# A change to a kernel

A Trainium2 kernel in raw Bass. Each change is traced through the code before it is run; then its result is given, and at the end why.

## The inputs

From the reference program:

~~~python
D_MODEL = 1024
BATCH = 1
SEQ = 512
DEPTH = 2
GRID_W = 64
CTX_LEN = 256
N_HEADS = 8
QK_NOPE = 64
QK_ROPE = 32
V_HEAD = 64
Q_LORA = 384
KV_LORA = 256
W_ATTN_IN = Q_LORA + KV_LORA + QK_ROPE
ATTN_SCALE = 1.0 / math.sqrt(QK_NOPE + QK_ROPE)
Q_BLOCK = 128
ROPE_THETA = 10000.0
FOURIER_GROUPS = 6
FOURIER_GROUP_W = 64
W_FOURIER = FOURIER_GROUPS * FOURIER_GROUP_W
SSM_GROUP_W = 16
SSM_GROUPS = 24
SSM_STATE = 64
W_SSM = SSM_GROUPS * SSM_GROUP_W
W_IN = W_ATTN_IN + W_FOURIER + W_SSM
N_BRANCH = 3
D_FF = 4 * D_MODEL
EPS = 1e-6
kernel_name = "hybrid_mla_fnet_s5_prefix_block"
~~~

The reference program's inputs, by name, type and shape:

~~~text
x: float32 [1, 512, 1024]
c: float32 [1, 1024]
ctx: float32 [1, 256, 1024]
c_ctx: float32 [1024]
ada_w: float32 [2, 1024, 6144]
ada_b: float32 [2, 6144]
ln1: float32 [2, 1024]
ln2: float32 [2, 1024]
w_in: float32 [2, 1024, 1440]
q_norm: float32 [2, 384]
w_uq: float32 [2, 384, 768]
kv_norm: float32 [2, 256]
w_ukv: float32 [2, 256, 1024]
ssm_a_re: float32 [2, 2, 24, 64]
ssm_a_im: float32 [2, 2, 24, 64]
ssm_log_step: float32 [2, 2, 24]
ssm_b_re: float32 [2, 2, 24, 64, 16]
ssm_b_im: float32 [2, 2, 24, 64, 16]
ssm_c_re: float32 [2, 2, 24, 16, 64]
ssm_c_im: float32 [2, 2, 24, 16, 64]
ssm_d: float32 [2, 384]
w_glu: float32 [2, 384, 384]
b_glu: float32 [2, 384]
w_br_attn: float32 [2, 512, 1024]
w_br_fourier: float32 [2, 384, 1024]
w_br_ssm: float32 [2, 384, 1024]
w_gate: float32 [2, 1024, 3072]
b_gate: float32 [2, 3072]
w_out: float32 [2, 1024, 1024]
w_mlp1: float32 [2, 1024, 4096]
w_mlp2: float32 [2, 4096, 1024]
final_norm: float32 [1024]
~~~

## The kernel

This version passes the check below. Parts that the changes do not touch are left out, as marked.

~~~python
from contextlib import ExitStack
import numpy as np
import concourse.bass as bass
from concourse import mybir
F32 = mybir.dt.float32
F32R = mybir.dt.float32r
ALU = mybir.AluOpType
ACT = mybir.ActivationFunctionType
AXX = mybir.AxisListType.X
P = 128
D = 1024
KD = D // P
LAT, CTX = 512, 256
TOK = LAT + CTX
DEPTH = 2
# ... lines 16 to 35 left out
EPS = 1e-6
N_IN, N_GATES, N_BRANCH, N_OUT, QUARTERS = 12, 24, 10, 8, 4
N_PAIRS = 4
GATES, BRANCHES = N_IN, N_IN + N_GATES + N_PAIRS
OUTS = BRANCHES + N_BRANCH
MLP = OUTS + N_OUT
N_TILES = MLP + QUARTERS * 16
ENDS = (2, 5, 9)
TURN = (0, 3, 1, 2)
VALUES_PAIR = (2, 3)
def slots(l):
    before, between = 16, 5 - (l == 0)
    gates = [("gate", k) for k in range(3 - 2 * l, N_GATES)]
    return (gates[:before - 1] + [("y", i) for i in range(3)] + gates[before - 1:before - 1 + between]
# ... lines 50 to 55 stand in the diff
ADA_AFTER = {3: 2, 4: 3}
DOT_SLOTS, DOT_AHEAD = 2, 6
ROW5 = ADA_TILES - KD
ROW5_FIRST = ADA_TILES
IN_TABLES, OUT_TABLES = (24, 25, 27, 28, 30, 31), (40, 41, 43, 44, 46, 47)
DOT_KINDS = ((0, 0, ROW5, KD, 2), (1, 0, ROW5, KD, 7), (1, 1, 0, 2 * KD, 11), (0, 1, 0, ADA_TILES, 20))
VECTORS_AT = (2, 7, 19)
def dot_plan():
    items, c, t, free = [], None, 0, 0
    for col, layer, first, n, start in DOT_KINDS:
        if col != c:
            items.append(("vector", col, VECTORS_AT[sum(i[0] == "vector" for i in items)]))
            c = col
        t, free = max(t, start), 0 if start > t else free
# ... lines 70 to 99 left out
        self.sem, self.book, self.new = sem, book, {}
        self.n, self.body, self.first = 0, None, 0
    def mark(self, key, by=1):
        self.n += by
        self.new[key] = (self.n, self.body)
        return by
    def at(self, key, turn=0):
        n, body = self.book.get(key, (1, None))
        if body is not None:
            n = turn * self.book["loop", body] + n
        return n
# ... lines 111 to 117 left out
def build(nc, A, out, book):
    ctx = ExitStack()
    with ctx:
        BASE = 1152
        EXTRA, CONST = BASE, BASE + 15744
        RING = CONST + 8640
        HREG = RING + (RAW_SLOTS + 2 * W_SLOTS) * KD * P * 4
        REST = HREG + 2 * KD * TOK * 4
        def at(name, off, shape, dt=F32):
            return nc.alloc_sbuf_tensor_at(name, shape, dt, offset=off)
# ... lines 128 to 148 left out
        gain = const("gain", [P, DEPTH, 2, KD, 2])
# ... lines 150 to 162 left out
        raw = at("raw", RING, [P, RAW_SLOTS, KD * P])
        whi = at("whi", RING + RAW_SLOTS * 4096, [P, W_SLOTS, KD * P], F32R)
        wlo = at("wlo", RING + (RAW_SLOTS + W_SLOTS) * 4096, [P, W_SLOTS, KD * P], F32R)
# ... lines 166 to 238 left out
        s5 = [Tables(), Tables()]
        L0, L1 = s5
# ... lines 241 to 244 left out
        L0.b_in = rest("b_in0", 16896, [P, 2, GROUPS, GP])
# ... lines 246 to 255 left out
        L1.b_in = rest("b_in1", W + 5120, [P, 2, GROUPS, GP])
# ... lines 257 to 274 left out
        ps = ctx.enter_context(nc.psum_tensor("ps", [P, 4, 1024], F32))
# ... lines 276 to 293 left out
        ada_turned = signal("ada_turned")
        ada_ready = signal("ada_ready")
# ... lines 296 to 305 left out
        prep_loaded = signal("prep_loaded")
        prep_c_loaded = signal("prep_c_loaded")
        prep_act = signal("prep_act")
        prep_dve = signal("prep_dve")
# ... lines 310 to 326 left out
        lo_ready = signal("lo_ready")
# ... lines 328 to 416 left out
        def product(pe, p, w, kts, xh, xl, n, first, last):
            ins = None
            for i, (kw, kx) in enumerate(kts):
                for j, (ww, xx) in enumerate(((whi, xh), (whi, xl), (wlo, xh))):
# ... lines 421 to 425 left out
        def high_step(pe, p, w, k, n):
            for ww in (whi, wlo):
                for h, a, b in halves_of(n):
                    pe.matmul(bank(p, h, a, b), ww[:, w % W_SLOTS, k * P:(k + 1) * P], hh[:, k, a:b],
                              start=(k == 0 and ww is whi), stop=False)
        def low_step(pe, p, w, k, n):
            for h, a, b in halves_of(n):
                ins = pe.matmul(bank(p, h, a, b), whi[:, w % W_SLOTS, k * P:(k + 1) * P], hl[:, k, a:b],
# ... lines 434 to 489 left out
        def pe_end(pe, key, n, w, xh, xl):
            for h in range(2):
                a, b = h * (n // 2), (h + 1) * (n // 2)
                for k in range(FULL, KD):
# ... lines 494 to 502 left out
                    for i in range(KD):
                        for j, (ww, xx) in enumerate(((whi, xh), (whi, xl), (wlo, xh))):
# ... lines 505 to 514 left out
        def pe_start(pe, key, n, w):
            pe.wait_ge(x_add.sem, x_add.at(added(key, KD - 2, 1)))
            for h in range(2):
                a, b = h * (n // 2), (h + 1) * (n // 2)
                for k in range(KD):
                    pe.wait_ge(hi_ready.sem, hi_ready.at((*key, k, h)))
                    for i in range(3):
                        if h == 0 and k == 0:
                            wait_w(pe, w + i)
                        for ww in (whi, wlo):
                            pe.matmul(half_bank_of(i, n, h), ww[:, (w + i) % W_SLOTS, k * P:(k + 1) * P], hh[:, k, a:b],
                                      start=(k == 0 and ww is whi), stop=False)
                    pe.wait_ge(lo_ready.sem, lo_ready.at((*key, k, h)))
                    for i in range(3):
                        ins = pe.matmul(half_bank_of(i, n, h), whi[:, (w + i) % W_SLOTS, k * P:(k + 1) * P], hl[:, k, a:b],
# ... lines 530 to 558 left out
        def pe_first(pe, s):
            i, u = divmod(s, 4)
            sums = first_home(i)[0]
            if u == 0 and i >= 2:
                pe.wait_ge(ada_row.sem, ada_row.at(("first", i - 2)))
                pe.wait_ge(ada_ready.sem, ada_ready.at(("gain", 0, 0, 2 * (i - 2))))
            pe.wait_ge(ada_full[s].sem, ada_full[s].at(s))
            for k in range(2):
                for j in range(2):
                    r = 32 * (2 * k + j)
                    ins = pe.matmul(sums[r:r + 32], svec[:, 2 * u + k, :], ada_first[s][:, 512 * k + 256 * j:512 * k + 256 * j + 256],
                                    start=(u == 0), stop=(u == 3))
            ins.then_inc(ada_used.sem, ada_used.mark(("first", s)))
        def pe_first_turn(pe, i):
            _, rows, o = first_home(i)
            if i == 0:
                pe.wait_ge(ones_ready.sem, ones_ready.at("pick"))
            pe.wait_ge(ada_row.sem, ada_row.at(("first", i)))
            for q in range(2):
                ins = pe.matmul(o[:, q], rows[:, q * P:(q + 1) * P], pick_two[:, :, :], start=True, stop=True, skip_group_check=True)
            ins.then_inc(ada_turned.sem, ada_turned.mark(("first", i)))
        def act_first_rows(act, i):
            sums, rows, _ = first_home(i)
            act.wait_ge(ada_used.sem, ada_used.at(("first", 4 * i + 3)))
            if i >= 2:
                act.wait_ge(ada_turned.sem, ada_turned.at(("first", i - 2)))
            act.copy(rows, sums).then_inc(ada_row.sem, ada_row.mark(("first", i)))
        def dve_first(dve, i):
            o = first_home(i)[2]
            dve.wait_ge(ada_turned.sem, ada_turned.at(("first", i)))
            dve.tensor_tensor(ada[:, 0, 4 * i:4 * i + 4, :].rearrange("p (j q) c -> p q j c", q=2), o,
                              ada_b[:, 0, 4 * i:4 * i + 4].rearrange("p (j q) -> p q j", q=2).unsqueeze(3).to_broadcast(
                                  [P, 2, 2, 2]), ALU.add).then_inc(ada_ready.sem, ada_ready.mark(("first", i)))
            dve.wait_ge(ada_ready.sem, ada_ready.at(("first", i)))
# ... lines 593 to 614 left out
        def dve_ada(dve, i):
# ... lines 616 to 618 left out
            dve.tensor_tensor(ada[:, l, 8 * b:8 * b + 8, :].rearrange("p (j q) c -> p q j c", q=2), o,
                              ada_b[:, l, 8 * b:8 * b + 8].rearrange("p (j q) -> p q j", q=2).unsqueeze(3).to_broadcast(
                                  [P, 2, 4, 2]), ALU.add).then_inc(ada_ready.sem, ada_ready.mark(i))
            dve.wait_ge(ada_ready.sem, ada_ready.at(i))
# ... lines 623 to 630 left out
        def dve_dot(dve, i):
# ... lines 632 to 638 left out
            if l == 0 and c and at_ % 2:
                dve.wait_ge(dot_used.sem, dot_used.at(i))
                dve.tensor_tensor(ada[:, 0, at_ - 1:at_ + 1, :], ada[:, 0, at_ - 1:at_ + 1, :],
                                  ada_b[:, 0, at_ - 1:at_ + 1].unsqueeze(2).to_broadcast([P, 2, 2]), ALU.add).then_inc(
                                      ada_ready.sem, ada_ready.mark(("row", at_)))
        def dve_dots_done(dve):
# ... lines 645 to 648 left out
            dve.tensor_tensor(ada[:, 1, two:, 0], ada[:, 1, two:, 0], ada_b[:, 1, two:], ALU.add).then_inc(
                ada_ready.sem, ada_ready.mark("dots"))
            dve.wait_ge(ada_ready.sem, ada_ready.at("dots"))
# ... lines 652 to 655 left out
        def dve_gain(dve, l, w, k0, k1, n):
            r0 = ada_tile((1, 4)[w], k0)
            dve.scalar_tensor_tensor(gain[:, l, w, k0:k1, 0:n], ada[:, l, r0:r0 + k1 - k0, 0:n], 1.0,
                                     ln[:, l, w, k0:k1].unsqueeze(2).to_broadcast([P, k1 - k0, n]),
                                     ALU.add, ALU.mult).then_inc(ada_ready.sem, ada_ready.mark(("gain", l, w, k0)))
            dve.wait_ge(ada_ready.sem, ada_ready.at(("gain", l, w, k0)))
        def first_gain_constant(dve, i):
            k0 = 2 * i
            dve.scalar_tensor_tensor(gain[:, 0, 0, k0:k0 + 2], ada_b[:, 0, 4 * i + 2:4 * i + 4].unsqueeze(2).to_broadcast([P, 2, 2]),
                                     1.0, ln[:, 0, 0, k0:k0 + 2].unsqueeze(2).to_broadcast([P, 2, 2]),
                                     ALU.add, ALU.mult).then_inc(ada_ready.sem, ada_ready.mark(("constant", i)))
        def first_gain(dve, i):
            k0 = 2 * i
            o = first_home(i)[2][:, :, 1]
            g = gain[:, 0, 0, k0:k0 + 2, :]
            dve.tensor_tensor(o, o, ln[:, 0, 0, k0:k0 + 2].unsqueeze(2).to_broadcast([P, 2, 2]), ALU.mult).then_inc(
                ada_ready.sem, ada_ready.mark(("scaled", i)))
            dve.wait_ge(ada_ready.sem, ada_ready.at(("scaled", i)))
            dve.tensor_tensor(g, o, g, ALU.add).then_inc(ada_ready.sem, ada_ready.mark(("gain", 0, 0, k0)))
            dve.wait_ge(ada_ready.sem, ada_ready.at(("gain", 0, 0, k0)))
# ... lines 676 to 679 left out
        def pe_half(pe, l, h):
            c = h // 2
            pe.wait_ge(prep_dve.sem, prep_dve.at((l, "bin", c)))
            if h >= 2:
                pe.wait_ge(prep_act.sem, prep_act.at((l, "bin", h - 2)))
            for j in range(2):
                for ri in range(2):
                    ins = pe.transpose(half_bank(l, h)[:, (2 * j + ri) * P:(2 * j + ri + 1) * P],
                                       s5[l].bin[c % len(s5[l].bin)][:, ri, 2 * (h % 2) + j].rearrange("p s q -> p (s q)"), ident[:, :])
            ins.then_inc(prep_pe.sem, prep_pe.mark((l, "bin", h)))
        def pe_kernels(pe, l, c):
            pe.wait_ge(prep_dve.sem, prep_dve.at((l, "out", c)))
# ... lines 692 to 695 left out
            o, cz = kernel_bank(l, c), s5[l].cz[c % len(s5[l].cz)]
            for d in range(2):
                for ri in range(2):
                    for j in range(SG):
                        ins = pe.matmul(o[32 * j:32 * j + GP, 112 - 112 * d:240 - 112 * d], s5[l].bbz[:, d, ri, SG * c + j, :],
# ... lines 701 to 718 left out
        def act_kernels(act, l, c):
# ... lines 720 to 723 left out
            act.copy(s5[l].vsb[:, u, :], kernel_bank(l, c)).then_inc(prep_act.sem, prep_act.mark((l, "v", c)))
        def store_outputs(sp, l, c):
            u = c % len(s5[l].cz)
            sp.wait_ge(prep_dve.sem, prep_dve.at((l, "out", c)))
            sp.dma_start(cout_d[l].rearrange("p (r g s) -> p r g s", r=2, g=GROUPS)[:, :, SG * c:SG * c + SG, :],
                         s5[l].cz[u][:, :, :, 1:CH + 1, :].rearrange("p r g a b -> p r g (a b)")).then_inc(
                             c_stored[u].sem, c_stored[u].mark((l, c), 16))
        def store_kernels(sp, l, c):
            u = c % 2
            sp.wait_ge(prep_act.sem, prep_act.at((l, "v", c)))
            for j in range(SG):
                v = s5[l].vsb[32 * j:32 * j + GP, u, 0:P]
# ... lines 736 to 738 left out
        def exponents(act, l):
            step_sizes(act, l)
            magnitudes(act, l)
            sines(act, l)
        def small(l, i):
            return rates[:, i, :] if l == 0 and i < 3 else s5[l].abuf[:, i, :]
        def step_sizes(act, l):
            if l:
                act.wait_ge(prep_loaded.sem, prep_loaded.at(l))
            act.activation(small(l, 3), small(l, 2), ACT.Exp).then_inc(prep_act.sem, prep_act.mark((l, "dt")))
        def magnitudes(act, l):
            abuf = s5[l].abuf
            act.wait_ge(prep_dve.sem, prep_dve.at((l, "dta")))
            act.activation(abuf[:, 6, :], abuf[:, 4, :], ACT.Exp).then_inc(prep_act.sem, prep_act.mark((l, "mag")))
        def sines(act, l):
            abuf = s5[l].abuf
            act.wait_ge(prep_dve.sem, prep_dve.at((l, "angle")))
            act.activation(abuf[:, 8, :], abuf[:, 7, :], ACT.Sin)
            act.activation(abuf[:, 9, :], abuf[:, 7, :], ACT.Sin, scale=0.5).then_inc(
                prep_act.sem, prep_act.mark((l, "sin")))
        def pe_layer(pe, l):
            n, ncl = (TOK, NC) if l == 0 else (LAT, NCL)
            t0 = l * N_TILES
            full = [(k, k) for k in range(KD)]
            def tile(i, p):
                wait_w(pe, t0 + i)
                product(pe, p, t0 + i, full, hh, hl, TOK if i < 6 else n, True, True).then_inc(
                    w_used.sem, w_used.mark(t0 + i))
            def first_tiles(tiles, k):
                pe.wait_ge(hi_ready.sem, hi_ready.at((l, 1, k)))
                for i in tiles:
                    high_step(pe, i, t0 + i, k, TOK)
                pe.wait_ge(lo_ready.sem, lo_ready.at((l, 1, k)))
                for i in tiles:
                    ins = low_step(pe, i, t0 + i, k, TOK)
                    if k == KD - 1:
                        ins.then_inc(w_used.sem, w_used.mark(t0 + i))
# ... lines 776 to 793 left out
                    pe.wait_ge(bu_dve.sem, bu_dve.at((l, q - 2)))
                for ri in range(2):
                    for j in range(4):
                        g = 4 * q + j
                        ins = pe.matmul(ps[:, p, ri * 512 + j * NC:ri * 512 + (j + 1) * NC], bint[:, g, ri, :],
                                        us[:, g, :], start=True, stop=True)
                ins.then_inc(bu_done.sem, bu_done.mark((l, q)))
            if l == 0:
                for i in range(2):
                    wait_w(pe, i)
                    for h, a, b in halves_of(TOK):
                        pe.wait_ge(hi_ready.sem, hi_ready.at((0, 1, 0) if h else "piece"))
                        for ww in (whi, wlo):
                            pe.matmul(bank(i, h, a, b), ww[:, i, 0:P], hh[:, 0, a:b], start=(ww is whi), stop=False)
# ... lines 808 to 827 stand in the diff
                    first_tiles((2,), k)
                for k in range(6, KD):
                    first_tiles(range(3), k)
                tile(3, 3)
                pe.wait_ge(in_dve.sem, in_dve.at((0, 1)))
                tile(4, 1)
                pe.wait_ge(in_dve.sem, in_dve.at((0, 2)))
                tile(5, 2)
                pe.wait_ge(in_act.sem, in_act.at((0, 3)))
                halves(0)
                pe.wait_ge(in_dve.sem, in_dve.at((0, 0)))
                tile(6, 0)
                halves(1)
                pe.wait_ge(in_act.sem, in_act.at((0, 4)))
                tile(7, 1)
                halves(2)
# ... lines 844 to 875 left out
            else:
                pe_start(pe, (1, 1), TOK, t0)
# ... lines 878 to 934 left out
            def project(p, h2, block, xs, m, first, last):
                w = (t0 + pair_tile(h2)) % W_SLOTS
                hi, lo = (v[:, w, block * P:block * P + P] for v in (whi, wlo))
# ... lines 938 to 941 left out
            def project_q(h2, j, kts=range(KQ), p=None):
                if j == 0 and kts[0] == 0:
                    wait_w(pe, t0 + pair_tile(h2))
# ... lines 945 to 948 left out
                if kts[-1] == KQ - 1:
                    if j:
                        ins.then_inc(w_used.sem, w_used.mark(t0 + pair_tile(h2)))
# ... lines 952 to 977 left out
            for s, (what, k) in enumerate(order):
# ... lines 979 to 1008 left out
                elif what == "key":
                    wait_w(pe, t0 + pair_tile(0))
# ... lines 1011 to 1014 left out
            def branch(seq):
# ... lines 1016 to 1029 left out
                for i, (xh, xl, k) in enumerate(xs):
                    b = 10 * m + first + i
                    t = t0 + BRANCHES + b // 8
# ... lines 1033 to 1123 left out
            w = t0 + OUTS
# ... lines 1125 to 1139 left out
            base = t0 + MLP
# ... lines 1141 to 1171 left out
                            pe_kernels(pe, 1, c)
            if l == 0:
                pe.wait_ge(dot_used.sem, dot_used.at(len(DOT_ITEMS) - 1))
                pe.wait_ge(prep_act.sem, prep_act.at((1, "v", S5_PARTS - 1)))
            pe_end(pe, (l + 1, 1), n, base + QUARTERS * 16 - 4, midh, midl)
        block = ctx.enter_context(nc.Block())
        @block.tensor
        def _(pe):
            pe.wait_ge(ones_ready.sem, ones_ready.at(1))
            pe.wait_ge(silu_ready.sem, silu_ready.at(0))
            for s in range(2):
                pe_first(pe, s)
            pe_first_sums(pe)
# ... lines 1185 to 1191 stand in the diff
            pe_spread(pe, (DEPTH, 1), LAT, 1)
        w_main = A["w_main"]
        n_all = DEPTH * N_TILES
        @block.sync
        def _(sp):
            def load_ada(step):
                if step < 8 * ADA_FIRST:
                    w, slot = ada_first[step], step
                else:
                    w, slot = ada_slot(step)
                sp.dma_start(w[:], A["ada_w"][step]).then_inc(ada_full[slot].sem, ada_full[slot].mark(step, 16))
            def load_w(t):
                if t >= RAW_SLOTS:
                    sp.wait_ge(w_split.sem, 2 * (t - RAW_SLOTS + 1))
                sp.dma_start(raw[:, t % RAW_SLOTS, :], w_main[t]).then_inc(raw_full[t % RAW_SLOTS].sem, 16)
            def load_dot(i):
                u, item = i % DOT_SLOTS, DOT_ITEMS[i]
                if item[0] == "vector":
                    v = A["c_rows"][item[1]]
                    src = bass.AP(v.tensor, v.offset, [(0, P), (1, D)])
                else:
                    src = A["ada_dot"][ROW5_FIRST + item[4] - ROW5 if item[3] == 0 else item[4]]
                sp.dma_start(dot_w[u][:], src).then_inc(dot_full[u].sem, dot_full[u].mark(i, 16))
            for j in range(4):
                sp.dma_start(x[:, 2 * j:2 * j + 2, :], A["x_t"][:, 2 * j:2 * j + 2, :]).then_inc(
# ... lines 1217 to 1249 left out
                        load_dot(i)
            for h in range(2):
                for k in range(0, KD, 1 + h):
                    sp.wait_ge(fin_ready.sem, fin_ready.at((k, h)))
                    sp.dma_start(out[:, k, 256 * h:256 * h + 256], xo[:, k, 256 * h:256 * h + 256]).then_inc(
                        out_stored.sem, out_stored.mark((k, h), 16))
            sp.wait_ge(out_stored.sem, out_stored.at((KD - 2, 1)))
        @block.gpsimd
        def _(pool):
            def split(t0, u, i):
                pool.wait_ge(raw_full[u % 2].sem, i * 32 + 16 * (u // 2 + 1))
                if t0:
                    pool.wait_ge(w_used.sem, i * 4 + (u - 3))
# ... lines 1263 to 1274 stand in the diff
            with pool.Fori(1, n_all // W_SLOTS) as i:
                for u in range(W_SLOTS):
                    split(True, u, i)
        def act_square(act, key, n, k, h=None):
            a, b = (0, n) if h is None else (h * (n // 2), (h + 1) * (n // 2))
            if key != (0, 1):
                act.wait_ge(x_add.sem, x_add.at(added(key, k, h)))
            elif k % 2 == 0:
                act.wait_ge(x_part[k // 2].sem, x_part[k // 2].at(0))
            if k >= 2:
                act.wait_ge(sq_used.sem, sq_used.at((key, max(k - 2, 1)) if h is None or k < FULL + 2 else (key, k - 2, h)))
            act.activation(sqt[:, k % 2, a:b], x[:, k, a:b], ACT.Square).then_inc(
                sq_ready.sem, sq_ready.mark((key, k) if h is None else (key, k, h)))
# ... lines 1288 to 1324 left out
                ins = act.activation(hh[:, k, a:b], nt_home(key, n, k, h)[:, c:c + b - a], ACT.Identity,
                                     bias=ada[:, l, at_, s:s + 1])
            ins.then_inc(hi_ready.sem, hi_ready.mark((*key, k, h)))
        def act_hi(act, l, w, n, k):
            at_ = ada_tile(0 if w == 1 else 3, k)
            pieces = (l, w, k) == (0, 1, 0)
            act.wait_ge(nt_ready.sem, nt_ready.at("piece" if pieces else (l, w, k)))
            for s, (a, b) in enumerate(spans(n)):
                if pieces and s:
                    act.wait_ge(nt_ready.sem, nt_ready.at((l, w, k)))
                ins = act.activation(hh[:, k, a:b], nt[:, k % 2, a:b], ACT.Identity, bias=ada[:, l, at_, s:s + 1])
                if pieces and s == 0:
                    ins.then_inc(hi_ready.sem, hi_ready.mark("piece"))
            ins.then_inc(hi_ready.sem, hi_ready.mark((l, w, k)))
# ... lines 1339 to 1351 stand in the diff
                load_c(act, 0)
            else:
                act_norm(act, (1, 1), TOK)
            if l == 0:
                act.wait_ge(lo_ready.sem, lo_ready.at((0, 1, KD - 1)))
            else:
                act.wait_ge(lo_ready.sem, lo_ready.at((1, 1, KD - 1, 1)))
                act.wait_ge(bin_stored.sem, bin_stored.at(S5_PARTS - 1))
                act.wait_ge(x_spilled.sem, x_spilled.at(l))
                for j in range(2):
                    act.wait_ge(c_stored[j].sem, c_stored[j].at((1, S5_PARTS - 2 + j)))
                    act.wait_ge(v_stored[j].sem, v_stored[j].at((1, S5_PARTS - 2 + j)))
                act.dma_start(bint[:].rearrange("p g r s -> p (g r s)"), bin_d).then_inc(
                    bint_in.sem, bint_in.mark(l, 16))
# ... lines 1366 to 1403 left out
            def load_transforms():
                for dst, src in ((dft_l, "dft_l"), (dft_c, "dft_c"), (c64, "c64")):
                    act.dma_start(dst[:], A[src]).then_inc(dft_in.sem, dft_in.mark(l, 16))
# ... lines 1407 to 1525 left out
            def states_late():
# ... lines 1527 to 1531 left out
                act.dma_start(wglu[:].rearrange("p k m -> p (k m)"), A["w_glu"][l]).then_inc(
# ... lines 1533 to 1555 left out
            for s, (what, k) in enumerate(order):
# ... lines 1557 to 1567 left out
                elif what == "gate":
# ... lines 1569 to 1574 left out
                    if s == glu0 - 2:
                        for i in range(3):
                            gelu_y(i)
                        act.dma_start(vws[0][:], A["w_v"][l, 0]).then_inc(vw_in[0].sem, vw_in[0].mark((l, 0), 16))
# ... lines 1579 to 1603 left out
            for h2 in range(4):
                if h2 < 3:
                    if h2:
                        act.wait_ge(v_done.sem, v_done.at((l, h2 - 1)))
                    act.dma_start(vws[(h2 + 1) % 2][:], A["w_v"][l, h2 + 1]).then_inc(
# ... lines 1609 to 1658 left out
            act.dma_start(x[:, :, :], A["x_t"] if l == 0 else x_d).then_inc(x_in.sem, x_in.mark(("out", l), 16))
# ... lines 1660 to 1666 left out
            act.wait_ge(lo_ready.sem, lo_ready.at((l, 2, KD - 1, 1)))
# ... lines 1668 to 1696 left out
        def load_ab(act, l):
            act.dma_start(s5[l].abuf[:, 0:3, :], A["ssm_a"][l]).then_inc(prep_loaded.sem, prep_loaded.mark((l, "a"), 16))
            act.dma_start(s5[l].b_in[:], A["ssm_b"][l]).then_inc(prep_loaded.sem, prep_loaded.mark(l, 16))
        def load_c(act, l):
            act.dma_start(s5[l].c_in[:], A["ssm_c"][l]).then_inc(prep_c_loaded.sem, prep_c_loaded.mark(l, 16))
        @block.scalar
        def _(act):
            act.dma_start(early[:], A["early"]).then_inc(early_in.sem, early_in.mark(0, 16))
            act.wait_ge(ones_ready.sem, ones_ready.at(1))
            act.activation(sm[:, 0:1], eps_col[:, 0:1], ACT.Silu).then_inc(silu_ready.sem, silu_ready.mark("table"))
            act.wait_ge(early_in.sem, early_in.at(0))
            act.activation(svec[:, :, 0:2], cvec, ACT.Silu).then_inc(silu_ready.sem, silu_ready.mark(0))
            for k in range(KD):
# ... lines 1710 to 1718 stand in the diff
            for k in range(1, KD, 2):
                act.wait_ge(fin_ready.sem, fin_ready.at((k, 1)))
                act.dma_start(out[:, k, LAT // 2:], xo[:, k, LAT // 2:]).then_inc(odd_stored.sem, odd_stored.mark(k, 16))
            act.wait_ge(odd_stored.sem, odd_stored.at(KD - 1))
        def add_squares(dve, key, k, n, h=None):
            a, b = (0, n) if h is None else (h * (n // 2), (h + 1) * (n // 2))
            dve.wait_ge(sq_ready.sem, sq_ready.at((key, k) if h is None else (key, k, h)))
            if k > 1:
                dve.wait_ge(sq_used.sem, sq_used.at((key, k - 1) if h is None or k == FULL else (key, k - 1, h)))
            if k:
                dve.tensor_tensor(sqa[:, a:b], sqt[:, 0, a:b] if k == 1 else sqa[:, a:b], sqt[:, k % 2, a:b],
                                  ALU.add).then_inc(sq_used.sem, sq_used.mark((key, k) if h is None else (key, k, h)))
        def first_invert(dve):
# ... lines 1732 to 1748 left out
        def normalised(dve, key, n, k, h):
# ... lines 1750 to 1757 left out
            if k >= 2:
                dve.wait_ge(lo_ready.sem, lo_ready.at((*key, k - 2, h)))
            for _, a, b, s in half_spans(n)[h]:
                c = a - h * (n // 2)
                ins = dve.scalar_tensor_tensor(nt_home(key, n, k, h)[:, c:c + b - a], x[:, k, a:b],
                                               gain[:, l, w - 1, k, s:s + 1], norm_bank(n, h)[:, c:c + b - a],
# ... lines 1764 to 1767 left out
        def low_half(dve, key, n, k, h):
# ... lines 1769 to 1773 left out
            for _, a, b, s in half_spans(n)[h]:
                c = a - h * (n // 2)
                ins = dve.scalar_tensor_tensor(hl[:, k, a:b], nt_home(key, n, k, h)[:, c:c + b - a], ada[:, l, at_, s:s + 1],
                                               hh[:, k, a:b].bitcast(F32), ALU.add, ALU.subtract)
            ins.then_inc(lo_ready.sem, lo_ready.mark((*key, k, h)))
# ... lines 1779 to 1815 left out
        def dve_norm(dve, l, w, n, first=0, last=KD):
            def lo(k):
                dve.wait_ge(hi_ready.sem, hi_ready.at((l, w, k)))
                at_ = ada_tile(0 if w == 1 else 3, k)
                for s, (a, b) in enumerate(spans(n)):
                    ins = dve.scalar_tensor_tensor(hl[:, k, a:b], nt[:, k % 2, a:b], ada[:, l, at_, s:s + 1],
                                                   hh[:, k, a:b].bitcast(F32), ALU.add, ALU.subtract)
                ins.then_inc(lo_ready.sem, lo_ready.mark((l, w, k)))
            dve.wait_ge(rstd_spread.sem, rstd_spread.at((l, w)))
            for k in range(first, last):
                if k >= 2:
                    dve.wait_ge(lo_ready.sem, lo_ready.at((l, w, k - 2)))
                for s, (a, b) in enumerate(spans(n)):
                    ins = dve.scalar_tensor_tensor(nt[:, k % 2, a:b], x[:, k, a:b], gain[:, l, w - 1, k, s:s + 1],
# ... lines 1830 to 1838 left out
                ropes.sem, ropes.mark((*key, 0)))
            dve.tensor_tensor(second[64:96, 0:n], src[96:128, 0:n], rope[96:128, 0:n], ALU.mult).then_inc(
                ropes.sem, ropes.mark((*key, 1)))
            dve.wait_ge(ropes.sem, ropes.at((*key, 1)))
            dve.tensor_tensor(part[64:96, 0:n], second[64:96, 0:n], part[64:96, 0:n], ALU.add).then_inc(
                ropes.sem, ropes.mark((*key, 2)))
        def dve_layer(dve, l):
            n, ncl = (TOK, NC) if l == 0 else (LAT, NCL)
            order = slots(l)
            def inputs(i):
                dve.wait_ge(w_used.sem, w_used.at(l * N_TILES + i))
                dve.tensor_copy(zs[:, i, :, :].rearrange("p s (h c) -> p s h c", h=2),
                                pair(i, TOK).rearrange("p h (c s) -> p s h c", s=CH)).then_inc(
# ... lines 1852 to 1863 stand in the diff
                for i in range(3):
                    inputs(i)
                table_rows(dve, 0)
                for c in range(S5_PARTS):
                    input_tables(dve, 0, c)
                dve.wait_ge(consts_in.sem, consts_in.at(0))
                dve.tensor_scalar(b_gate[:], b_gate[:], 0.5, None, ALU.mult).then_inc(
                    ada_ready.sem, ada_ready.mark("gate"))
                spread_inputs(dve, 0)
                for c in range(S5_PARTS):
                    output_tables(dve, 0, c)
                dve.tensor_copy(ones_r[:], ones[:]).then_inc(ones_ready.sem, ones_ready.mark(("rounded", 0)))
                dve.wait_ge(c_stored[0].sem, c_stored[0].at((0, 3)))
# ... lines 1877 to 1880 left out
            def square_low(j):
                m = TOK if j < KKV else n
                dve.wait_ge(sn_hi.sem, sn_hi.at((l, j)))
                dve.tensor_tensor(sq_lo[:, j, 0:m], sq_s[:, j, 0:m], sq_hi[j][:, 0:m].bitcast(F32),
                                  ALU.subtract).then_inc(sn_lo.sem, sn_lo.mark((l, j)))
            def scale(q, src, rs, kts, m):
                if q == 0:
                    dve.tensor_scalar(qkn[:, l, 0:KQ], qkn[:, l, 0:KQ], SCALE, None, ALU.mult).then_inc(
                        rstd_ready.sem, rstd_ready.mark((l, "gain")))
                    dve.wait_ge(rstd_ready.sem, rstd_ready.at((l, "gain")))
# ... lines 1891 to 1943 left out
            def fold(u):
                rows = FOLD_ROWS[u][1] - FOLD_ROWS[u][0]
                dve.wait_ge(fr_odd.sem, fr_odd.at((l, u)))
                for o, k, near, far in ((of[:, 2 * u], rows, ALU.subtract, ALU.add),
                                        (ob if u else of[:, 1], FOLD_TWINS[u], ALU.add, ALU.subtract)):
# ... lines 1949 to 1990 left out
            dve.tensor_tensor(kkl[0][64:96, :], kk[64:96, 1, :], kkh[64:96, 0, :].bitcast(F32), ALU.subtract).then_inc(
# ... lines 1992 to 2010 left out
            for k in range(KKV):
                dve.wait_ge(z_hi.sem, z_hi.at((l, 1, k)))
                dve.tensor_tensor(zkvl[k][:, :], zkv[:, k, :], zkvh[:, k, :].bitcast(F32), ALU.subtract).then_inc(
                    z_lo.sem, z_lo.mark((l, 1, k)))
            for k in range(KQ):
                dve.wait_ge(z_hi.sem, z_hi.at((l, 0, k)))
                dve.tensor_tensor(zql[:, k, 0:n], zq[:, k, 0:n], zqh[:, k, 0:n].bitcast(F32), ALU.subtract).then_inc(
# ... lines 2018 to 2027 left out
            def low_query(h2, j, p):
                dve.wait_ge(q_hi.sem, q_hi.at((l, h2, j)))
                dve.tensor_tensor(qql[j][:, 0:n], ps[:, p, 0:n], qqh[:, j, 0:n].bitcast(F32),
                                  ALU.subtract).then_inc(q_lo.sem, q_lo.mark((l, h2, j)))
            def low_keys(h2, j, p=2):
                dve.wait_ge(k_hi.sem, k_hi.at((l, h2, j)))
                dve.tensor_tensor(kkl[j][0:64, :], ps[64 * j:64 * j + 64, p, 0:TOK], kkh[0:64, j, :].bitcast(F32),
                                  ALU.subtract).then_inc(k_lo.sem, k_lo.mark((l, h2, j)))
# ... lines 2036 to 2044 left out
            for h2 in range(4):
# ... lines 2046 to 2056 left out
                for u, (j, b) in enumerate(units):
# ... lines 2058 to 2067 left out
                    if h2 == 2 and 5 <= u < 8:
                        dve.wait_ge(os_hi.sem, os_hi.at((l, u - 5)))
                        dve.tensor_tensor(osl[:, u - 5, 0:n], osm[:, u - 5, 0:n], osh[:, u - 5, 0:n].bitcast(F32),
                                          ALU.subtract).then_inc(os_lo.sem, os_lo.mark((l, u - 5)))
# ... lines 2072 to 2078 left out
                else:
                    for i in range(3):
                        dve.wait_ge(os_hi.sem, os_hi.at((l, 3 + i)))
                        dve.tensor_tensor(ofl[:, i, 0:n], of[:, i, 0:n], ofh[:, i, 0:n].bitcast(F32),
                                          ALU.subtract).then_inc(os_lo.sem, os_lo.mark((l, 3 + i)))
# ... lines 2084 to 2088 left out
                dve.tensor_tensor(oal[:, h2, 0:n], ps[:, 3, 0:n], oah[:, h2, 0:n].bitcast(F32),
                                                    ALU.subtract).then_inc(ol_ready.sem, ol_ready.mark((l, h2)))
            def split_low(m):
                dve.wait_ge(msplit_h.sem, msplit_h.at((l, m)))
                dve.scalar_tensor_tensor(ml[:, m, 0:n], mf[:, m % 2, 0:n], 0.5, mh[:, m, 0:n].bitcast(F32),
                                         ALU.mult, ALU.subtract).then_inc(msplit_l.sem, msplit_l.mark((l, m)))
# ... lines 2095 to 2136 left out
            dve.wait_ge(lo_ready.sem, lo_ready.at((l, 2, KD - 1, 1)))
            base = l * N_TILES + MLP
            for t in range(QUARTERS * 16 - 4):
                q, m = divmod(t, 16)
                if m < KD:
# ... lines 2142 to 2149 left out
                    dve.tensor_tensor(midl[:, m, 0:n], sq, midh[:, m, 0:n].bitcast(F32),
                                      ALU.subtract).then_inc(midl_ready.sem, midl_ready.mark((l, q, m)))
                else:
                    m -= KD
                    dve.wait_ge(w_used.sem, w_used.at(base + t))
                    if l == 0 and q == 0 and m % 2 == 0:
                        dve.wait_ge(ada_ready.sem, ada_ready.at(("row", ROW5 + m + 1)))
# ... lines 2157 to 2159 left out
                if l == 0:
                    if KD <= t < KD + 5:
                        (coefficients, powers, inverses, input_weights, table_rows)[t - KD](dve, 1)
# ... lines 2163 to 2175 left out
        def do(dve, ins, key):
            ins.then_inc(prep_dve.sem, prep_dve.mark(key))
            dve.wait_ge(prep_dve.sem, prep_dve.at(key))
# ... lines 2179 to 2189 left out
        def cmul(dve, o_re, o_im, xr, xi, yr, yi, ta, tb, negate=False, key=None):
            tt(dve, ta, xr, yr, ALU.mult)
            tt(dve, tb, xi, yi, ALU.mult)
            tt(dve, o_re, ta, tb, ALU.subtract)
            tt(dve, ta, xr, yi, ALU.mult)
            tt(dve, tb, xi, yr, ALU.mult)
            if negate:
                stt(dve, o_im, ta, -1.0, tb, ALU.mult, ALU.subtract, key)
            else:
                tt(dve, o_im, ta, tb, ALU.add, key)
        def coefficients(dve, l):
            a_re, a_im, dt_, dr, th, r, t = (small(l, i) for i in (0, 1, 3, 4, 5, 7, 11))
            if l:
                dve.wait_ge(prep_loaded.sem, prep_loaded.at(l))
            else:
                dve.wait_ge(early_in.sem, early_in.at(0))
            dve.wait_ge(prep_act.sem, prep_act.at((l, "dt")))
            tt(dve, th, dt_, a_im, ALU.mult)
            tt(dve, dr, dt_, a_re, ALU.mult, (l, "dta"))
            big, two_pi = 12582912.0, 2 * np.pi
            c1 = 6.28125
            c2 = float(np.float32(np.floor((two_pi - c1) * 2**20) / 2**20))
            c3 = float(np.float32(two_pi - c1 - c2))
            ts(dve, t, th, float(1 / two_pi), big, ALU.mult, ALU.add)
            ts(dve, t, t, big, None, ALU.subtract)
            stt(dve, r, t, -c1, th, ALU.mult, ALU.add)
            stt(dve, r, t, -c2, r, ALU.mult, ALU.add)
            stt(dve, r, t, -c3, r, ALU.mult, ALU.add)
            pi = float(np.nextafter(np.float32(np.pi), np.float32(0)))
            do(dve, dve.tensor_scalar(r, r, pi, -pi, ALU.min, ALU.max), (l, "angle"))
        def powers(dve, l):
            transition(dve, l)
            for by in (1, 2, 4):
                doubled(dve, l, by)
        def transition(dve, l):
            mag, s1, sh, cs, t = (small(l, i) for i in (6, 8, 9, 10, 11))
            pw8 = s5[l].pw8
            dve.wait_ge(prep_act.sem, prep_act.at((l, "mag")))
            dve.wait_ge(prep_act.sem, prep_act.at((l, "sin")))
            tt(dve, t, sh, sh, ALU.mult)
            ts(dve, cs, t, -2.0, 1.0, ALU.mult, ALU.add)
            do(dve, dve.memset(pw8[:, 0, 0, :], 1.0), (l, "one"))
            do(dve, dve.memset(pw8[:, 0, 1, :], 0.0), (l, "nought"))
            tt(dve, pw8[:, 1, 0, :], mag, cs, ALU.mult)
            tt(dve, pw8[:, 1, 1, :], mag, s1, ALU.mult)
        def doubled(dve, l, by):
            pw8, (t1, t2) = s5[l].pw8, s5[l].t_in
            src, dst, f = pw8[:, 1:1 + by], pw8[:, 1 + by:1 + 2 * by], pw8[:, by]
            br, bi = (f[:, c].unsqueeze(1).to_broadcast([P, by, GROUPS]) for c in range(2))
            ta, tb = (v[:, 0:by * GROUPS].rearrange("p (a b) -> p a b", b=GROUPS) for v in (t1, t2))
            cmul(dve, dst[:, :, 0], dst[:, :, 1], src[:, :, 0], src[:, :, 1], br, bi, ta, tb, False, (l, "power", by))
        def inverses(dve, l):
            a_re, a_im, t, u, ar1, wr, wi = (small(l, i) for i in (0, 1, 11, 12, 13, 14, 15))
            pw8 = s5[l].pw8
# ... lines 2244 to 2258 left out
            tt(dve, wi, wi, t, ALU.subtract)
            tt(dve, wi, wi, u, ALU.mult)
        def input_weights(dve, l):
            b_in, bb, (t1, t2) = s5[l].b_in, s5[l].bbz[:, 1], s5[l].t_in
            dve.wait_ge(prep_loaded.sem, prep_loaded.at(l))
            wrb, wib = (small(l, i).unsqueeze(2).to_broadcast([P, GROUPS, GP]) for i in (14, 15))
            ta, tb = (v[:, 0:GROUPS * GP].rearrange("p (a b) -> p a b", b=GP) for v in (t1, t2))
            cmul(dve, bb[:, 0], bb[:, 1], b_in[:, 0], b_in[:, 1], wrb, wib, ta, tb)
        def table_rows(dve, l):
            pw8, p_in, p_out = s5[l].pw8, s5[l].p_in, s5[l].p_out
# ... lines 2269 to 2274 left out
        def spread_inputs(dve, l):
            bbz = s5[l].bbz
# ... lines 2277 to 2286 left out
        def input_tables(dve, l, c):
            turns = len(s5[l].bin)
            if c >= turns:
                dve.wait_ge(prep_pe.sem, prep_pe.at((l, "bin", 2 * (c - turns) + 1)))
            wide(dve, s5[l].bbz[:, 1], s5[l].p_in, SG * c, CH, s5[l].bin[c % turns], s5[l].t_in, False, (l, "bin", c))
        def output_tables(dve, l, c):
            turns = len(s5[l].cz)
# ... lines 2294 to 2299 left out
                dve.wait_ge(prep_pe.sem, prep_pe.at((l, "v", c - turns)))
                dve.wait_ge(c_stored[u].sem, c_stored[u].at((l, c - turns)))
            wide(dve, s5[l].c_in, s5[l].p_out, SG * c, CH + 2, s5[l].cz[u], s5[l].t_out, True, (l, "out", c))
        @block.vector
        def _(dve):
            dve.memset(svec[:], 0.0).then_inc(ones_ready.sem, ones_ready.mark("svec"))
            dve.memset(ones[:], 1.0).then_inc(ones_ready.sem, ones_ready.mark(0))
            dve.memset(eps_col[:], EPS).then_inc(ones_ready.sem, ones_ready.mark(1))
            dve.wait_ge(ones_ready.sem, ones_ready.at(1))
            dve.wait_ge(early_in.sem, early_in.at(0))
            for i in range(4):
                first_gain_constant(dve, i)
            dve.tensor_tensor(pick_two[:, :, :], pick[:, 0:2], pick[:, 2:4], ALU.add).then_inc(
                ones_ready.sem, ones_ready.mark("pick"))
# ... lines 2314 to 2323 stand in the diff
            book[s.name] = s.new
def lay_out(inp):
    f = np.ascontiguousarray
    a = {k: np.asarray(v) for k, v in inp.items()}
    L = DEPTH
    rows = np.concatenate([a["x"][0], a["ctx"][0]], 0)
    t = {"x_t": f(rows.T.reshape(KD, P, TOK).transpose(1, 0, 2))}
    def tiles(w):
        k, m = w.shape
        return w.reshape(k // P, P, m // P, P).transpose(2, 1, 0, 3).reshape(m // P, P, k)
    def cols(v):
        return np.moveaxis(v.reshape(*v.shape[:-1], -1, P), -1, 0)
    order = np.argsort([ada_tile(r, k) for r in range(6) for k in range(KD)])
    aw = a["ada_w"][0].reshape(KD, P, ADA_TILES, P)[:, :, order].reshape(KD, P, ADA_BLOCKS, D)
# ... lines 2338 to 2389 left out
    t["ssm_b"] = f(np.stack([a[n].transpose(0, 1, 3, 2, 4).reshape(L, P, GROUPS, GP)
# ... lines 2391 to 2397 left out
        np.eye(P, dtype=np.float32))], 1))
# ... lines 2399 to 2433 left out
~~~

## The check

Each version is built for the chip and then run in the instruction-level simulator with its race detector on. The run must end, and the outputs must be finite and agree with the reference within bounds. A version can fail by a data race, a semaphore race, a deadlock, NaN or inf, wrong values, a read of memory that it has not written, or a refusal by the build. The simulator fills memory that was never written with NaN and refuses most reads of bytes that still belong to an earlier tile. The race detector takes semaphore waits and drains, with what follows from them, as order. Queue order serves between TensorE's matmuls and transposes, except in the row-tile case below; on another engine it does not order a compute instruction's write after an earlier compute instruction's read, whatever the distance. It also counts as data races, when nothing orders them, two engines on one PSUM bank and 32-partition quadrant, reads included; two matmuls from different row tiles of one tiling mode into one bank and quadrant; and two Pool instructions in which different Q7 cores both read or both write the same 16 partitions, the cores being counted from each operand's start partition. A wait on an engine's compute instruction covers its earlier compute instructions. Most reads of SBUF or PSUM bytes last written under another tensor's name are refused, padding included.

## Change 1, to the kernel above

~~~diff
--- before.py
+++ after.py
@@ -50,6 +50,7 @@
             + [("glu", o) for o in range(3)] + gates[before - 1 + between:]
             + [("key", 0), ("query", 0), ("query", 1)])
 RAW_SLOTS, W_SLOTS = 2, 4
+LO_PART = 256
 ADA_TILES = 48
 ADA_BLOCKS = ADA_TILES // 8
 ADA_FIRST, ADA_MIXER = 2, ADA_BLOCKS - 1
@@ -808,20 +809,13 @@
                 pe.wait_ge(lo_ready.sem, lo_ready.at((0, 1, 0)))
                 for i in range(2):
                     low_step(pe, i, i, 0, TOK)
-                for s in (4, 5):
-                    pe_first(pe, s)
-                first_tiles(range(2), 1)
-                for i in (1, 2):
-                    for s in range(4 * i + 2, 4 * i + 4):
-                        pe_first(pe, s)
-                    pe_first_turn(pe, i)
-                    first_tiles(range(2), 2 * i)
-                    for s in range(4 * i + 4, 4 * i + 6):
-                        pe_first(pe, s)
-                    first_tiles(range(2), 2 * i + 1)
-                for s in range(14, 16):
-                    pe_first(pe, s)
-                pe_first_turn(pe, 3)
+                for k in range(1, 6):
+                    if k % 2:
+                        pe_first_turn(pe, (k + 1) // 2)
+                    if k < 5:
+                        for s in range(2 * k + 6, 2 * k + 8):
+                            pe_first(pe, s)
+                    first_tiles(range(2), k)
                 wait_w(pe, 2)
                 pe.wait_ge(ada_ready.sem, ada_ready.at(("gain", 0, 0, 6)))
                 for k in range(6):
@@ -1185,7 +1179,11 @@
             for s in range(2, 4):
                 pe_first(pe, s)
             pe_first_turn(pe, 0)
+            for s in range(4, 6):
+                pe_first(pe, s)
             pe_first_spread(pe)
+            for s in range(6, 8):
+                pe_first(pe, s)
             for l in range(DEPTH):
                 pe_layer(pe, l)
             pe_sums(pe, (DEPTH, 1), LAT, 1)
@@ -1263,12 +1261,16 @@
                 if not t0 and u == 0:
                     pool.wait_ge(sq_used.sem, sq_used.at(((0, 1), KD - 1)))
                 if not t0 and u == 2:
-                    pool.wait_ge(prep_dve.sem, prep_dve.at((0, "power", 2)))
+                    pool.wait_ge(lo_ready.sem, lo_ready.at((0, 1, 3)))
                 pool.sem_inc(w_turn.sem, 1)
                 pool.tensor_scalar(whi[:, u, :], raw[:, u % 2, :], 1.0, 0.0, ALU.mult, ALU.add).then_inc(
                     w_split.sem, 1)
                 pool.wait_ge(w_split.sem, i * 8 + (2 * u + 1))
-                pool.tensor_tensor(wlo[:, u, :], raw[:, u % 2, :], whi[:, u, :].bitcast(F32), ALU.subtract).then_inc(
+                c = KD * P - LO_PART if t0 or u >= 2 else 0
+                for a in range(0, c, LO_PART):
+                    pool.tensor_tensor(wlo[:, u, a:a + LO_PART], raw[:, u % 2, a:a + LO_PART],
+                                       whi[:, u, a:a + LO_PART].bitcast(F32), ALU.subtract)
+                pool.tensor_tensor(wlo[:, u, c:], raw[:, u % 2, c:], whi[:, u, c:].bitcast(F32), ALU.subtract).then_inc(
                     w_split.sem, 1)
             for u in range(W_SLOTS):
                 split(False, u, 0)
@@ -1339,13 +1341,21 @@
         def act_layer(act, l):
             n, ncl = (TOK, NC) if l == 0 else (LAT, NCL)
             if l == 0:
-                for i in range(4):
-                    if i:
-                        act_first_rows(act, i)
-                    if i == 2:
-                        act.dma_start(s5[0].b_in[:], A["ssm_b"][0]).then_inc(prep_loaded.sem, prep_loaded.mark(0, 16))
-                    for k in range(2 * i, 2 * i + 2):
-                        act_hi(act, 0, 1, TOK, k)
+                act_hi(act, 0, 1, TOK, 0)
+                act_first_rows(act, 1)
+                act_hi(act, 0, 1, TOK, 1)
+                act_first_rows(act, 2)
+                for k in range(2, 4):
+                    act_hi(act, 0, 1, TOK, k)
+                step_sizes(act, 0)
+                magnitudes(act, 0)
+                act_first_rows(act, 3)
+                act.dma_start(s5[0].b_in[:], A["ssm_b"][0]).then_inc(prep_loaded.sem, prep_loaded.mark(0, 16))
+                for k in range(4, 6):
+                    act_hi(act, 0, 1, TOK, k)
+                sines(act, 0)
+                for k in range(6, KD):
+                    act_hi(act, 0, 1, TOK, k)
                 for dst, name in ((b_gate, "b_gate"), (qkn, "qkn"), (b_glu, "b_glu"), (ssm_d, "ssm_d"),
                                   (fnorm, "fnorm"), (rope, "rope")):
                     act.dma_start(dst[:], A[name]).then_inc(consts_in.sem, consts_in.mark(0, 16))
@@ -1710,9 +1720,6 @@
                 act_square(act, (0, 1), TOK, k)
             act_first_root(act)
             act_first_rows(act, 0)
-            step_sizes(act, 0)
-            magnitudes(act, 0)
-            sines(act, 0)
             for l in range(DEPTH):
                 act_layer(act, l)
             act_norm(act, (DEPTH, 1), LAT)
@@ -1852,12 +1859,15 @@
                     in_dve.sem, in_dve.mark((l, i)))
             if l == 0:
                 for i in range(4):
-                    if i:
-                        dve_first(dve, i)
-                        first_gain(dve, i)
+                    dve_first(dve, i)
+                    first_gain(dve, i)
                     dve_norm(dve, 0, 1, TOK, 2 * i, 2 * i + 2)
-                    if i in (0, 1):
-                        doubled(dve, 0, i + 1)
+                    if i == 1:
+                        coefficients(dve, 0)
+                    if i == 2:
+                        transition(dve, 0)
+                doubled(dve, 0, 1)
+                doubled(dve, 0, 2)
                 doubled(dve, 0, 4)
                 inverses(dve, 0)
                 input_weights(dve, 0)
@@ -2314,10 +2324,6 @@
             for k in range(1, KD):
                 add_squares(dve, (0, 1), k, TOK)
             first_invert(dve)
-            dve_first(dve, 0)
-            first_gain(dve, 0)
-            coefficients(dve, 0)
-            transition(dve, 0)
             for l in range(DEPTH):
                 dve_layer(dve, l)
         for s in signals:
~~~

### Trace

1. The hunks, in order.
   - `LO_PART = 256` is a new constant.
   - PE layer 0 replaces the interleave of `pe_first` 4..15, `pe_first_turn` 1..3 and `first_tiles` 1..5 with one loop over k. It touches `first_home` banks, `ada_used` and `ada_turned`.
   - PE prologue: `pe_first` 4, 5 move before `pe_first_spread`, and 6, 7 after it.
   - Pool: the wait at u == 2 becomes `lo_ready` (0,1,3), and the `wlo` subtraction is cut into pieces of 256 columns.
   - ACT layer 0: `act_hi`, `act_first_rows`, `step_sizes`, `magnitudes`, `sines` and the `b_in` load are reordered. The three exponent calls leave the ACT prologue.
   - DVE: `dve_first(0)` and `first_gain(0)` enter the loop. `coefficients` goes after i = 1, `transition` after i = 2, and `doubled` 1, 2 after the loop. The prologue calls go.

2. Pool pieces. For t0 false and u = 0, 1, c = 0: no piece, then one instruction over 0:1024. For u = 2, 3 and the Fori, c = 768: pieces at 0, 256, 512, then 768:1024. All 1024 columns are written once. Only the last increments, so `w_split` still gains 2 per slot and `i * 8 + (2 * u + 1)` still holds (u = 3, i = 0: 7). Can SP reload `raw` under an earlier piece? The wait on the last piece covers the earlier ones. The pieces read `whi` after the `w_split` wait, and every core stays on its own partitions. The bitcast and dtypes are those of the one-piece form. This closes.

3. Is each `pe_first` still issued once and in order? Prologue: 0,1; 2,3; turn 0; 4,5; spread; 6,7. Loop: k=1 turn 1, then 8,9; k=2 10,11; k=3 turn 2, then 12,13; k=4 14,15; k=5 turn 3. All 16 steps and four turns appear, ascending, so the `mark` counts match issue order. Each turn i follows step 4i+3 and no turn falls inside an open group of four, so its `start=True` cannot clear a half-built sum.

4. Does PE against ACT deadlock? ACT runs hi 0, rows 1, hi 1, rows 2, hi 2, hi 3, dt, mag, rows 3, hi 4, hi 5, sin, hi 6, 7. Rows 1 waits `ada_used` for step 7, which precedes `pe_layer`. Turn 1 waits rows 1, which ACT issues after hi 0 only. Rows 2 waits step 11 and turn 0; step 11 comes at k=2, after `first_tiles(range(2), 1)`, which needs hi 1 and lo 1, both ahead of rows 2. Rows 3 waits step 15 and turn 1; step 15 comes after `first_tiles` 3, which needs hi 3, ahead of rows 3. Turn 3 at k=5 needs rows 3; before it `first_tiles` 4 needs hi 4, right after rows 3. No cycle here.

5. DVE in the same chain. i=0: turned 0, gain 0, norm 0,1 with hi 0,1. i=1: turned 1, norm 2,3, whose lo 3 needs hi 3. Then `coefficients` waits "dt"; ACT issues it right after hi 3. ACT `magnitudes` waits "dta", which `coefficients` gives after "dt". i=2: turned 2 comes from PE k=3, which needs rows 2. Norm 4,5 needs hi 4,5. `transition` waits "mag" and "sin"; `sines` follows hi 5 and needs "angle", already produced. i=3: turned 3, hi 6,7 last. No cycle.

6. The Pool wait. Lo 3 now stands behind rows 2, hence behind step 11; the old "power" 2 wait stood behind step 7. Could that trap PE? Tiles 0 and 1 use slots 0 and 1, which Pool splits before this wait, and `wait_w(pe, 2)` comes after k=5. Could SP be trapped? `load_w(4)` waits `w_split` 6, which needs slot 2; if it stood before the load of step 11 the chain would close on itself. SP's order is in the left-out lines, so nothing printed shows it. Does the old wait protect bytes? Lo 3 is later than everything through step 7, and scratch used by `doubled` is also used by `doubled(dve, 0, 4)` after the old wait, so the old wait cannot have guarded it.

7. PSUM. Steps 8 and 9 now follow turn 1 directly, while DVE may read and rewrite `o` of home 1. The earlier order had `first_tiles` 2 between, hence gain 2. Likewise steps 4, 5 now run while DVE handles `o` of home 0, and rows 2 on ACT can overlap DVE on home 1. The Trainium skill's PSUM page makes any two engines on one bank and quadrant a collision. `first_home` is left out. The printed waits are telling: `pe_first` for i waits `ada_row` and the gain of i - 2 only, and `act_first_rows` waits turned i - 2, the pattern of two homes alternating. The wait for gain 6 before tile 2 places the homes in `ps[:, 2]`, which has two banks, one for each parity. Step 8 waits gain 0 and step 12 waits gain 2, which orders reuse of each parity.

8. Does home 1 collide with the norm? Steps 4, 5 now precede the spread. The bank of the square sums is in left-out lines. Tile 3 takes `ps[:, 3]` only after all norms, which suits a spread living there, and banks of `ps[:, 0]` and `ps[:, 1]` are free before tile 0. Printed lines show no overlap.

9. SBUF. `act_first_rows(2)` waits turned 0 and (3) waits turned 1, so the alternate `rows` buffers are safe. The `b_in` load now follows rows 3, thus step 15, instead of rows 2, thus step 11: a stronger guard for anything beneath it. `input_weights` still waits `prep_loaded`. `rates` stays live until `inverses` as before, so the later reads by `step_sizes` and `coefficients` find it. `gain` is initialised by `first_gain_constant`; `first_gain` reads it after the "scaled" wait, which covers earlier DVE work.

10. DVE internals. `doubled` 1, 2, 4 still run in order after `transition` writes power 1. `tt` and its kin are left out, but the same chains run unchanged inside each function. `nt[:, k % 2]` is rewritten only after lo k-2. No neighbour of the moved calls shares an operand with them.

11. Weighing. No cycle appears on PE, ACT, DVE and Pool, the counts stay consistent, and the split is complete. The riskiest new access is PE steps 4, 5 and 8, 9 beside DVE on the other home's `o`; it is closed by the i - 2 waits with alternating banks, as far as printed. The remaining risk is a bank clash in left-out placements. The forecast is a pass.

Verdict before the run: it passes the check (chance of passing: 77 in 100).

### Result

The version passed the check. It also gave the right result on a Trainium2 chip.

## Why change 1 passed

A near version failed with a data race:

~~~text
PsumBankConflict: PSUM bank conflict (core 0): DVE READ(ps) and the earlier PE WRITE(ps) both use PSUM bank 5, partitions 0-31, and nothing orders them: the earlier instruction is PE instruction #164 and engine DVE is only synchronized with PE instructions through #140.
Prior Instruction I-424 :  PE Matmult out=[dt.float32@ps_set+2560:[[4096, 128], [1, 384]]] in=[dt.float32r@hl_71_set+1152:[[6144, 128], [1, 384]], dt.float32r@whi_68_set+2176:[[4096, 128], [1, 128]]] start_tensor_calc=False stop_tensor_calc=False tile_size=(128, 128) tile_position=(0, 0) 
[cut]
~~~

From that version to this one:

~~~diff
--- before.py
+++ after.py
@@ -818,4 +818,5 @@
                     first_tiles(range(2), k)
                 wait_w(pe, 2)
+                pe.wait_ge(ada_ready.sem, ada_ready.at(("gain", 0, 0, 6)))
                 for k in range(6):
                     first_tiles((2,), k)
~~~

The riskiest place is the hand-over of one PSUM bank from the adaptation sums to tile 2. The change issues `pe_first_turn(pe, 3)` at k = 5, before `first_tiles(range(2), 5)`. DVE then reads its output `o` in `dve_first(dve, 3)` and `first_gain(dve, 3)`.

PE next starts tile 2. `wait_w(pe, 2)` and the hi/lo waits for k = 0..5 do not require `first_gain(dve, 3)`. The line that does is `pe.wait_ge(ada_ready.sem, ada_ready.at(("gain", 0, 0, 6)))`: DVE posts that value with its last read of `o`.

The near version lacks only this line. Its earlier instruction writes at element 2560 = 2 * 1024 + 512, which is `ps[:, 2, 512:896]`, bank 5. It reads `whi` at 2176 = 2 * 1024 + 128 and `hl` at 1152 = 768 + 384. That is slot 2, k = 1, second half: a `low_step` of tile 2. DVE was synchronised with PE only through #140. The DVE instruction is not printed; likely it is a read of home 3's `o` in `dve_first` or `first_gain`.

The rule, from the stated check, the message and the Trainium skill's PSUM page, is that two engines on one bank and quadrant need order. The earlier kernel already had this wait.

The trace in hindsight. Steps 4 and 5, on the cross-engine chains, and step 7, on the PSUM homes, carried the forecast. Step 7 quoted the gain 6 wait only as a clue to where the homes lie. Step 11 then credited "the i - 2 waits with alternating banks". Those order reuse among the sums, while tile 2 is held back by the gain 6 wait.

Step 10 is false in "No neighbour of the moved calls shares an operand with them": `doubled` 1, 2 and 4 now stand side by side and share `pw8` and `t_in`; the norms used to stand between them.

Steps 6, 7, 8 and 9 leaned on left-out lines: the SP order, `first_home`, the sums bank and the buffer placement. The pass settles those for this version in the simulator. The message fits the guess of `ps[:, 2]` for the odd home; the even home's bank is not shown.

To carry over. When matmuls, turns and DVE reads are reordered around a shared PSUM bank, find the first matmul of the bank's next user and check that a wait before it covers the other engine's last read; a wait on its SBUF operands need not.
